# A change to a kernel

A Trainium2 kernel in Tile. Each change is traced through the code before it is run; then its result is given, and at the end why.

## The inputs

From the reference program:

~~~python
D_MODEL = 1024
BATCH = 1
SEQ = 256
DEPTH = 1
HEAD_DIM = 64
N_HEADS_FOX = 8
N_HEADS_MOBA = 8
FOX_WIDTH = N_HEADS_FOX * HEAD_DIM
MOBA_WIDTH = N_HEADS_MOBA * HEAD_DIM
MIX_WIDTH = FOX_WIDTH + MOBA_WIDTH
IN_WIDTH = 3 * FOX_WIDTH + 3 * MOBA_WIDTH + N_HEADS_FOX
Q_BLOCK = 128
MOBA_BLOCK = 256
MOBA_TOPK = 3
MOBA_Q_CHUNK = 64
NUM_BUCKETS = 32
MAX_DISTANCE = 128
N_EXPERTS = 32
TOP_K = 4
D_EXPERT = D_MODEL
SWIGLU_LIMIT = 7.0
SWIGLU_ALPHA = 1.702
EXPERT_ROW_BLOCK = 128
RMS_EPS = 1e-6
D_FF = 2816
F_GROUPS = 4
F_GROUP_CH = 128
F_WIDTH = F_GROUPS * F_GROUP_CH
DA_HEADS = 4
DA_HEAD_DIM = 64
DA_V_DIM = 2 * DA_HEAD_DIM
QK_WIDTH = DA_HEADS * 2 * DA_HEAD_DIM
V_WIDTH = DA_HEADS * DA_V_DIM
GATE_WIDTH = 2 * D_MODEL
IN_WIDTH_2 = F_WIDTH + 2 * QK_WIDTH + V_WIDTH + GATE_WIDTH
REL_BUCKETS = 32
REL_MAX_DIST = 128
NORM_EPS = 1e-6
SUBLN_EPS = 1e-5
_drawn_inputs = setup_inputs
def setup_inputs(seed=0):
    out = dict(first_inputs(seed))
    for name, value in second_inputs(seed + 1).items():
        if name != "x":
            out[name + "_2"] = value
    return out
def setup_inputs(seed=0):
    import zlib
    import numpy as np
    out = dict(_drawn_inputs(seed))
    spreads = {}
    factors = {'g_post_ffn': 3.39,
     'b_router': 2.841,
     'b_gate_up': 8.0,
     'b_down': 8.0,
     'ffn1_norm_2': 6.884,
     'mix_norm_2': 4.402,
     'lambda_q2_2': 37.52,
     'lambda_k2_2': 200.0,
     'subln_g_2': 179.325,
     'ffn2_norm_2': 29.562,
     'final_norm_2': 22.516,
     'rel_bias_2': 7.101,
     'lambda_k1_2': 4.118}
    for name, (base, spread) in spreads.items():
        noise = np.random.default_rng([zlib.crc32(name.encode()), seed]).standard_normal(out[name].shape)
        drawn = base * np.exp(spread * noise) if base else spread * noise
        out[name] = jnp.asarray(drawn.astype(out[name].dtype))
    for name, factor in factors.items():
        out[name] = (out[name] * factor).astype(out[name].dtype)
    return out
~~~

## The kernel

This version passes the check below. Parts that the changes do not touch are left out, as marked.

~~~python
import numpy as np
from contextlib import ExitStack
import concourse.bass as bass
import concourse.tile as tile
from concourse import mybir
import concourse._compat as _compat
def _quiet(msg, *args, **kwargs):
    pass
_compat.warn_once_per_call_stack = _quiet
_compat.log.warn_once_per_call_stack = _quiet
try:
    bass.log.warn_once_per_call_stack = _quiet
# ... lines 13 to 20 left out
OP = mybir.AluOpType
ET = mybir.EngineType
PSUM = bass.MemoryType.PSUM
AX = mybir.AxisListType
T, D, KD = 256, 1024, 8
NE, SL = 32, 64
# ... lines 27 to 39 left out
def _consts():
    p = np.arange(128)
    ident = np.eye(128)
    ones = np.ones((128, 128))
# ... lines 44 to 50 left out
    c1 = np.concatenate([ident, ones, iota, sel3, sel4], axis=1).astype(np.float32)
# ... lines 52 to 57 left out
    for g, (a, b) in enumerate(((0, 5), (2, 3), (1, 5), (2, 4))):
        r = slice(8 * g, 8 * g + 8)
# ... lines 60 to 78 left out
def build(tc, A, out, dbg=None):
# ... lines 80 to 85 left out
    def open_ring(n):
        cm = tc.tile_pool(name=f"ring{len(rings)}", bufs=1, reuse_waits="tile")
        rings.append({"pool": cm.__enter__(), "cm": cm, "slots": [None] * n})
# ... lines 89 to 101 left out
    ident, ones, iota, sel3 = c1[:, 0:128], c1[:, 128:256], c1[:, 256:384], c1[:, 384:416]
# ... lines 103 to 107 left out
    def add(key, src, cols=4096, parts=128):
        plan.append((key, src, cols, parts))
# ... lines 110 to 118 left out
    for e in range(NE):
# ... lines 120 to 131 left out
    plan_ffn("ffn1")
    for j in (1, 2, 3, 0):
        add(("win2", j), A["win2"][j])
    for j in (4, 5, 6, 7):
        add(("win2", j), A["win2"][j])
    add(("wf",), A["wf"])
    add(("wa",), A["wa"])
    for j in range(2):
        add(("wout2", j), A["wout2"][j])
    plan_ffn("ffn2")
    index = {it[0]: i for i, it in enumerate(plan)}
    tiles = {}
    state = {"issued": 0, "done": {}}
    first2 = index["ffn1", "gu", 0]
    last_e = index["gu", NE - 1, 0]
    second_e = index["dn", 1, 0]
    def fill():
        while state["issued"] < len(plan):
            i = state["issued"]
            key, src, cols, parts = plan[i]
            if src is None:
                state["small"]()
                state["issued"] += 1
                continue
            free = [(state["done"].get(c, 0) if c is not None else -1, r, n)
                    for r, rg in enumerate(rings[:1 if i >= first2 else 2 if i >= last_e else 4 if i >= second_e else 5])
                    for n, c in enumerate(rg["slots"]) if c is None or c in state["done"]]
            if not free:
                return
            _, r, n = min(free)
            rings[r]["slots"][n] = i
            t = rings[r]["pool"].tile([128, 4096], F32, name=f"ring{n}")
# ... lines 164 to 170 stand in the diff
    def chunk(key):
        return tiles[index[key]]
    def release(key):
        i = index[key]
        tiles.pop(i)
        state["done"][i] = len(state["done"])
        fill()
    def split(pool, src, shape, tag, bufs, pattern=None):
        hi = pool.tile(shape, F32R, name=tag + "h", bufs=bufs)
        lo = pool.tile(shape, F32R, name=tag + "l", bufs=bufs)
        nc.scalar.activation(hi, src, AF.Copy)
        nc.vector.tensor_tensor(lo, src, hi.bitcast(F32), op=OP.subtract)
        return hi, lo
    class Stream:
        def __init__(self, pool, pieces, bufs):
            self.pool, self.pieces, self.bufs = pool, pieces, bufs
            self.made, self.used, self.t = 0, 0, {}
        def _make(self, n):
            while self.made < min(n, len(self.pieces)):
                key, view, last = self.pieces[self.made]
                if key and index[key] not in tiles:
                    return
                src = view(chunk(key) if key else None)
                hi = self.pool.tile([128, 512], F32R, name="wh", bufs=self.bufs)
                lo = self.pool.tile([128, 512], F32R, name="wl", bufs=self.bufs)
                dh = hi
                dl = lo
                if len(src.shape) == 3:
                    dh = hi[:, :].rearrange("p (k n) -> p k n", k=src.shape[1])
                    dl = lo[:, :].rearrange("p (k n) -> p k n", k=src.shape[1])
                nc.scalar.activation(dh, src, AF.Copy)
                nc.vector.tensor_tensor(dl, src, dh.bitcast(F32), op=OP.subtract)
                if last:
# ... lines 204 to 210 left out
        def ahead(self, n=None):
            self._make(self.used + (self.bufs - 1 if n is None else n))
    def cols(key, kk=KD, tiles_=4):
        out_ = []
        for j in range(tiles_):
            for h in range(kk // 4):
                out_.append((key, lambda c, j=j, h=h: c.rearrange("p (k n) -> p k n", k=kk)[
                    :, 4 * h:4 * h + 4, 128 * j:128 * j + 128], j == tiles_ - 1 and h == kk // 4 - 1))
# ... lines 219 to 238 left out
    LNEXP = "natural_log_exp_and_others"
    nc.scalar.preload_act_table_set(LNEXP)
# ... lines 241 to 243 left out
    ps = fs.enter_context(tc.tile_pool(name="psa", bufs=2, space=PSUM))
    fp = ExitStack()
    pw = fp.enter_context(tc.tile_pool(name="pw", bufs=1, side="right"))
# ... lines 247 to 255 left out
    wr = keep.tile([128, KD, NE], F32, name="wr")
# ... lines 257 to 285 left out
    for c in range(2):
        p = ps.tile([128, 512], F32, name="mm")
        for i in range(4):
            nc.tensor.matmul(p[:, 128 * i:128 * i + 128], lhsT=sg[:, 4 * c + i:4 * c + i + 1].to_broadcast([128, 128]),
                             rhs=ident, start=True, stop=True, skip_group_check=True)
# ... lines 291 to 300 left out
    def ada_rows(j, r, tag="sc"):
# ... lines 302 to 308 left out
        if r == 0:
            ada_row[0] = pa.tile([128, 256], F32, name="row", bufs=1)
            nc.scalar.activation(ada_row[0], p, AF.Copy)
        else:
            nc.vector.tensor_add(ada_row[0], ada_row[0], p)
    def ada_sum(n, dst, b, row=None, tag="sc", bufs=2):
# ... lines 315 to 319 left out
        nc.vector.tensor_add(dst, pm[:, :, 0:n], b)
    def sumsq_tile(pool, pst, src, k, n=KD, eng="act"):
        sq = pool.tile([128, T], F32, name="sq", bufs=3)
        nc.scalar.activation(sq, src, AF.Square)
        nc.tensor.matmul(pst, lhsT=ones, rhs=sq, start=(k == 0), stop=(k == n - 1), skip_group_check=True)
    pss = ps.tile([128, T], F32, name="sc", bufs=2)
    for k in range(KD):
        sumsq_tile(pa, pss, xT[:, k], k)
    ada_rows(0, 0)
    def newton():
        ada_cols(0, 0, 8)
        return pa.tile([128, T], F32, name="sq", bufs=3)
    rs = rstd_of(pa, pss, D, 1e-6, newton)
# ... lines 333 to 341 left out
    ws = Stream(pw, pieces, 4)
    first = [ps.tile([128, 2, T], F32, name="vv", bufs=2) for _ in range(2)]
    first += [ps.tile([128, 2, T], F32, name="mm") for _ in range(2)]
    def first_products(n, k):
        wh, wl = ws.get()
        for j in range(4):
            s = slice(128 * j, 128 * j + 128)
# ... lines 349 to 364 left out
    def high(k):
        ht[k] = pa.tile([128, T], F32, name="sq", bufs=3)
        nc.scalar.activation(ht[k], xr[:, k], AF.Identity, bias=mod[:, k:k + 1], scale=gm[:, k:k + 1])
        nc.scalar.activation(hh[:, k], ht[k], AF.Copy)
    def low(k):
        (nc.gpsimd if k else nc.vector).tensor_tensor(hl[:, k], ht.pop(k), hh[:, k].bitcast(F32), op=OP.subtract)
    def ahead(n):
        ws.ahead(min(n, 16 - ws.used))
    P = first_products
    seq = [(normed, 0), (normed, 1), (shift, 0), (scale, 0), (high, 0), (low, 0), (ahead, 1), (scale, 1), (high, 1),
           (low, 1), (ahead, 2)]
    seq += [(normed, k) for k in range(2, 6)] + [(ahead, 4), (P, 0, 0), (normed, 6), (normed, 7)]
    for q in range(4):
# ... lines 378 to 384 left out
        seq += [(P, 0, k + 1), (P, 1, k), (P, 1, k + 1), (ahead, 4)]
# ... lines 386 to 415 left out
    def proj_tile(st, p, bh, bl, kk=KD):
        for h in range(kk // 4):
            wh, wl = st.get()
            for i in range(4):
                k = 4 * h + i
                s = slice(128 * i, 128 * i + 128)
                mm3(p, wh[:, s], wl[:, s], bh[:, k], bl[:, k], k == 0, k == kk - 1)
            st.ahead()
    def proj_tok(st, p, bh, bl, between=None):
        for k in range(KD):
# ... lines 426 to 428 left out
            for tt in range(2):
                s = slice(128 * tt, 128 * tt + 128)
                mm3(p[tt], bh[:, k, s], bl[:, k, s], wh, wl, k == 0, k == KD - 1)
            st.ahead()
        return p
    bg = keep.tile([128, 3072], BF, name="bg")
    def expert_bias(i):
        b = chunk(("bexp",)) if i < 8 else None
        s, r = zip(*((slice(384 * j, 384 * j + 384), rest[:, 384 * (j % 4):384 * (j % 4) + 384])
                     for j in (i, i - 1, i - 3)))
        if i < 8:
            nc.scalar.activation(bg[0:96, s[0]], b[0:96, s[0]], AF.Copy)
            nc.gpsimd.tensor_tensor(r[0][0:64], b[0:64, s[0]], bg[0:64, s[0]], op=OP.subtract)
        if 1 <= i < 9:
            nc.scalar.activation(bg[0:64, s[1]], r[1][0:64], AF.Copy)
# ... lines 444 to 448 left out
    def q_tile(n, j):
        p = ps.tile([128, T], F32, name="mm")
        proj_tile(ws, p, hh, hl)
        nc.scalar.activation(qT[n][:, j], p, AF.Copy, scale=0.125)
    def k_tile(n, j):
        p = ps.tile([128, T], F32, name="mm")
        proj_tile(ws, p, hh, hl)
        nc.vector.tensor_copy(kT[n][:, j], p)
    proj_out("a")
    for j in range(2):
        nc.vector.tensor_copy(kT["a"][:, 2 * j:2 * j + 2], first[2 + j])
        nc.scalar.activation(qT["a"][:, 2 * j:2 * j + 2], first[j], AF.Copy, scale=0.125)
    for j in range(4):
        nc.gpsimd.tensor_copy(wf[:, :, 8 * j:8 * j + 8], wf8)
    ws.ahead()
    pf = ps.tile([128, T], F32, name="mm")
    proj_tile(ws, pf, hh, hl)
    z = pf8.tile([32, T], F32, name="z")
    az = pa.tile([32, T], F32, name="sq", bufs=3)
# ... lines 468 to 476 left out
    def cum_of(hd):
        cum[hd] = pf8.tile([32, T], F32R, name="cumS", bufs=2)
        nc.scalar.activation(cum[hd], cum["A"], AF.Copy, scale=sel32[0:32, hd:hd + 1])
    def forget_a():
        p = ps.tile([128, 2, 32], F32, name="sc", bufs=2)
        for tt in range(2):
            nc.tensor.transpose(p[:, tt], z[:, 128 * tt:128 * tt + 128], ident[0:32, 0:32])
        nc.vector.tensor_copy(lfT, p)
    def forget_b():
        pc = ps.tile([32, T], F32, name="sc", bufs=2)
        for tt in range(2):
            nc.tensor.matmul(pc, lhsT=lfT[:, tt], rhs=tri[:, T * tt:T * tt + T], start=(tt == 0), stop=(tt == 1))
        hi = pa.tile([32, T], F32R, name="sq", bufs=3)
        lo = pa.tile([32, T], F32, name="sq", bufs=3)
        t = pa.tile([32, T], F32, name="sq", bufs=3)
        cum["A"] = pf8.tile([32, T], F32, name="z")
        nc.scalar.activation(hi, pc, AF.Copy)
# ... lines 494 to 506 left out
    for tt, p in enumerate(proj_tok(ws, [ps.tile([128, 512], F32, name="mm") for _ in range(2)], hh, hl, between)):
# ... lines 508 to 511 left out
    def scores(h):
# ... lines 513 to 521 left out
        for i, nk in enumerate((128, 256)):
            qs = slice(128 * i, 128 * i + 128)
# ... lines 524 to 528 left out
    def soft(h):
# ... lines 530 to 535 left out
        for i, (c0, c1_, b0) in enumerate(((0, 128, 128), (128, 384, 0))):
# ... lines 537 to 543 left out
    def trans(h):
        s, _ = PT[h]
        pt = ps.tile([128, 384], F32, name="pt", bufs=1)
        for i in range(3):
            nc.tensor.transpose(pt[:, 128 * i:128 * i + 128], s[:, 128 * i:128 * i + 128], ident)
        st_[h] = pa.tile([128, 384], F32, name="st", bufs=2)
        if h % 2 or h > 7:
            nc.scalar.activation(st_[h], pt, AF.Copy)
        else:
            nc.vector.tensor_copy(st_[h], pt)
    def pv(h):
# ... lines 555 to 561 left out
        o = slice(64 * (h % 2), 64 * (h % 2) + 64)
# ... lines 563 to 570 left out
    def mixT(j, tag="sc", bufs=2):
        _, mx = pmix.pop(j)
        pt = ps.tile([128, T], F32, name=tag, bufs=bufs)
        for i in range(2):
            nc.tensor.transpose(pt[:, 128 * i:128 * i + 128], mx[:, i], ident)
        nc.scalar.activation(mh[:, j], pt, AF.Copy)
        nc.vector.tensor_tensor(ml[:, j], pt, mh[:, j].bitcast(F32), op=OP.subtract)
    proj_out("b")
    for h in range(8):
# ... lines 580 to 596 left out
        if h < 2:
            for k in range(4 * h, 4 * h + 4):
                if k == 4 * h + 2:
                    soft(h)
                wh, wl = ws.get()
                for tt in range(2):
                    t_ = slice(128 * tt, 128 * tt + 128)
                    mm3(pvb[tt], hh[:, k, t_], hl[:, k, t_], wh, wl, k == 0, k == 7)
                ws.ahead()
        elif h < 4:
            q_tile("b", 2 * h - 3)
        elif h < 7:
# ... lines 609 to 629 left out
    def out_products(n):
        for _ in range(n):
            k, c, tt = units.pop(0)
            if tt == 0:
                piece[c] = ws.get()
            wh, wl = piece[c]
            s = slice(128 * tt, 128 * tt + 128)
            mm3(wacc[c, tt], mh[:, k, s], ml[:, k, s], wh, wl, k == 0, k == KD - 1)
            if tt == 1:
                ws.ahead()
# ... lines 640 to 642 left out
    def modulation():
# ... lines 644 to 648 left out
        gain_["w"] = pa.tile([128, KD, NE], F32, name="wrg")
# ... lines 650 to 652 left out
    def along(dst, col, tag="sc", bufs=2, cs=(0, 1)):
        for c in cs:
            p = ps.tile([128, 512], F32, name=tag, bufs=bufs)
            for i in range(4):
                nc.tensor.matmul(p[:, 128 * i:128 * i + 128], lhsT=col[:, 4 * c + i:4 * c + i + 1].to_broadcast(
                    [128, 128]), rhs=ident, start=True, stop=True, skip_group_check=True)
            if dst[0] is None or c and dst[1] is None:
                dst[c] = p
            elif len(dst) == 2:
                nc.scalar.activation(dst[c], p, AF.Copy)
            else:
                for i in range(2):
                    nc.scalar.activation(dst[2 * c + i], p[:, 256 * i:256 * i + 256], AF.Copy)
# ... lines 666 to 673 left out
    def logits_sum(dst, row):
        nc.tensor.matmul(dst, lhsT=row, rhs=sel3, start=True, stop=True, skip_group_check=True)
    for h in range(8, 17):
# ... lines 677 to 699 left out
        if h == 13:
            gtmb = pa.tile([128, D], F32, name="csb")
        if h in (13, 14):
            along([gtmb[:, 0:512], gtmb[:, 512:1024]], gtm, cs=(h - 13,))
        if h == 14:
            lgc = pa.tile([128, NE], F32, name="lgc")
            p = ps.tile([128, NE], F32, name="sc", bufs=2)
# ... lines 707 to 710 left out
        if h == 15:
            xt = pa.tile([128, 2, D], F32, name="qkb")
            nc.scalar.dma_start(xt, A["x"])
            lgk = keep.tile([128, KD, NE], F32, name="wr")
            xw = lgk[:, 4:6]
            p = logits_rows(slice(0, T), "sc", 2)
            r = pa.tile([128, T], F32, name="sq", bufs=3)
            nc.vector.tensor_copy(r, p)
        if h == 16:
            p = ps.tile([128, 2, NE], F32, name="sc", bufs=2)
# ... lines 721 to 744 left out
    def squares(tt, c, src):
        junk = pa.tile([128, 512], BF, name="row", bufs=1)
        nc.scalar.activation(junk, src, AF.Square, scale=1.0 / 32.0, accum_out=ssq[:, tt, c:c + 1])
    def rstd1(dst, tt):
        r, v, n = (t[:, tt:tt + 1] for t in (dst, rv, rn))
# ... lines 750 to 752 left out
    def newton(dst, tt):
        r, v, n = (t[:, tt:tt + 1] for t in (dst, rv, rn))
# ... lines 755 to 757 left out
    h2t = keep.tile([128, 2, D], F32, name="bias8")
    lg, mk = lgk[:, 0:2], lgk[:, 2:4]
    def half(c):
        return slice(512 * c, 512 * c + 512)
# ... lines 762 to 765 left out
    def turned(tt, src):
        for c in range(2):
            p = flip[tt, c] = ps.tile([128, 4, 128], F32, name=("mm", "vv")[tt], bufs=2)
            for i in range(4):
                k = 4 * c + i
                nc.tensor.transpose(p[:, i], src[:, tt, 128 * k:128 * k + 128], ident)
    def taken(tt, eng):
        for c in range(2):
            d, p = xT[:, 4 * c:4 * c + 4, 128 * tt:128 * tt + 128], flip.pop((tt, c))
            if eng[c] == "a":
                nc.scalar.activation(d, p, AF.Copy)
# ... lines 777 to 782 left out
    def gain_h2(tt):
        for i in range(4):
            s = slice(256 * i, 256 * i + 256)
            nc.gpsimd.tensor_mul(h2t[:, tt, s], xt[:, tt, s], gfb[i])
    gfb = [pa.tile([128, 256], F32, name="mix", bufs=4) for _ in range(4)]
    pl = ps.tile([128, 2, NE], F32, name="mix", bufs=1)
    posm = keep.tile([128, 2, NE], F32, name="posm")
    gate = keep.tile([128, 2, NE], F32, name="gate")
    cnt = keep.tile([1, NE + 1], I32, name="cnt")
# ... lines 792 to 795 left out
    lrow = pa.tile([128, T], F32, name="sq", bufs=3)
    def logits_of(tt):
        t = slice(128 * tt, 128 * tt + 128)
# ... lines 799 to 841 left out
    rows = [pa.tile([128, 256], F32, name="sq", bufs=3) for _ in range(2)]
    for i in range(2):
        nc.scalar.activation(rows[i], pa_[:, 256 * i:256 * i + 256], AF.Copy)
    for tt in range(2):
        nc.vector.scalar_tensor_tensor(lg[:, tt], lg[:, tt], rs2[:, tt:tt + 1], lgc, op0=OP.mult, op1=OP.add)
    m8 = pa.tile([128, 2, 8], F32, name="m8")
    lr = pa.tile([128, 2, NE], F32, name="lr")
    nm2 = keep.tile([128, 2], F32, name="nm2")
    gs = keep.tile([128, 2], F32, name="gs")
    for tt in range(2):
# ... lines 852 to 856 left out
    pp = ps.tile([128, 2, NE], F32, name="mm", bufs=2)
    nc.tensor.matmul(pp[:, 0], lhsT=strict, rhs=mk[:, 0], start=True, stop=True, skip_group_check=True)
    nc.tensor.matmul(pp[:, 1], lhsT=ones, rhs=mk[:, 0], start=True, stop=False, skip_group_check=True)
    nc.tensor.matmul(pp[:, 1], lhsT=strict, rhs=mk[:, 1], start=False, stop=True, skip_group_check=True)
    pcnt = ps.tile([1, NE], F32, name="mm", bufs=2)
    for tt in range(2):
        nc.tensor.matmul(pcnt, lhsT=ones[:, 0:1], rhs=mk[:, tt], start=(tt == 0), stop=(tt == 1))
# ... lines 864 to 868 left out
    for tt in range(2):
        nc.vector.tensor_scalar(S0[:, tt], iota[:, 0:SL], posm[:, tt, 0:1], None, op0=OP.is_equal)
    h2_rows(1)
    dump("h2t", h2t)
    nc.vector.tensor_copy(cnt[:, 0:NE], pcnt)
    nc.vector.tensor_reduce(cnt[:, NE:NE + 1], pcnt, axis=AX.X, op=OP.max)
    turned(1, xt)
    taken(1, "aa")
    dump("x1", xT)
    pm = ps.tile([128, 4, 2], F32, name="mix", bufs=1)
    for i in range(4):
        nc.tensor.matmul(pm[:, i], lhsT=rows[i // 2][:, 128 * (i % 2):128 * (i % 2) + 128], rhs=sel4[:, 0:2], start=True,
                         stop=True, skip_group_check=True)
    p = ps.tile([128, 4, 128], F32, name="pt", bufs=1)
    for tt in range(2):
        for k in range(KD):
            nc.tensor.matmul(p[:, k % 4, 64 * (k // 4):64 * (k // 4) + 64], lhsT=h2t[:, tt, 128 * k:128 * k + 128],
                             rhs=S0[:, tt], start=(tt + k == 0), stop=(tt == 1), skip_group_check=True)
    nc.vector.tensor_add(m_, pm, b_)
    nc.vector.tensor_mul(gtf, mod[:, 40:48], V("g_post_ffn"))
    dump("posm", posm)
    fa.close()
    keep2 = ctx.enter_context(tc.tile_pool(name="keep2", bufs=1, side="right", reuse_waits="tile"))
    fm = ExitStack()
    pe = fm.enter_context(tc.tile_pool(name="pe", bufs=1, side="right", reuse_waits="tile"))
    xe = pe.tile([128, 4, 128], F32, name="xe", bufs=2)
    nc.scalar.activation(xe, p, AF.Copy)
    fs.close()
    ps = fm.enter_context(tc.tile_pool(name="pse", bufs=1, space=PSUM, reuse_waits="tile"))
    big = ExitStack()
    pacc = big.enter_context(tc.tile_pool(name="pacc", bufs=1, space=PSUM, side="right", reuse_waits="tile"))
    acc2 = [pacc.tile([128, 2, T], F32, name=f"acc{i}") for i in range(4)]
    acc = [acc2[k // 2][:, k % 2] for k in range(KD)]
    sel = pe.tile([128, NE], BF, name="sel")
    nc.vector.tensor_copy(sel, sel3)
    def slots(e, r, pair=None, S=None):
        z, nb = ("z", 1) if r else ("", 2)
        po = posm[:, :, e]
        if r:
# ... lines 908 to 916 stand in the diff
            nc.vector.tensor_scalar(pair[:, tt, c], iota[:, c], po[:, tt:tt + 1], gate[:, tt, e:e + 1],
                                    op0=OP.is_equal, op1=OP.mult)
        return S, pair
    def gather(S):
        p = ps.tile([128, 512], F32, name="rot", bufs=2)
        for tt in range(2):
            for h in range(2):
                nc.tensor.matmul(p[64 * h:64 * h + 64], lhsT=S[:, tt], rhs=h2t[:, tt, 512 * h:512 * h + 512],
                                 start=(tt == 0), stop=(tt == 1), skip_group_check=True)
        x = pe.tile([128, 512], F32, name="glu", bufs=1)
        nc.scalar.activation(x, p, AF.Copy)
# ... lines 928 to 939 stand in the diff
        nc.sync.dma_start(w, src)
        return w
    def gate_up(e, xe, r=0, hook=None):
        pg = ps.tile([128, 512], F32, name="h", bufs=2)
        pl_ = ps.tile([128, 512], F32, name="h", bufs=2)
# ... lines 945 to 958 stand in the diff
                        wk = w[:, kk, 1024 * i:1024 * i + 1024]
                    x = xe[:, k % 4, 64 * (k // 4):64 * (k // 4) + 64]
                    for hf in range(2):
                        nc.tensor.matmul(p[64 * hf:64 * hf + 64], lhsT=x, rhs=wk[:, 512 * hf:512 * hf + 512],
                                         start=False, stop=(k == KD - 1), skip_group_check=True)
            if hook:
                hook(j)
        g = pe.tile([128, 512], F32, name="glu", bufs=1)
# ... lines 967 to 976 stand in the diff
        for j in range(4):
# ... lines 978 to 984 stand in the diff
        lse = sel[0:96, e:e + 1].to_broadcast([96, SL])
        for oh_ in range(2):
            c = 2048 + 512 * oh_
            nc.tensor.matmul(py[64 * oh_:64 * oh_ + 64], lhsT=lse, rhs=bg[0:96, c:c + 512], start=True, stop=False,
                             skip_group_check=True)
        for c in range(2):
            w = None if r else chunk(("dn", e, c)).rearrange("p (k f) -> p k f", k=4)
            for j in range(4):
                if r:
                    wk = again(A["w_down"][e, 512 * c + 128 * j:512 * c + 128 * j + 128, :])
                else:
                    wk = w[:, j]
                for oh_ in range(2):
                    nc.tensor.matmul(py[64 * oh_:64 * oh_ + 64], lhsT=at[:, j, 64 * c:64 * c + 64],
                                     rhs=wk[:, 512 * oh_:512 * oh_ + 512], start=False, stop=(c == 1 and j == 3),
                                     skip_group_check=True)
        if r:
# ... lines 1002 to 1017 stand in the diff
            for oh_ in range(2):
                nc.tensor.matmul(acc[4 * oh_ + dd], lhsT=y[64 * oh_:64 * oh_ + 64, 128 * dd:128 * dd + 128],
                                 rhs=s[64 * oh_:64 * oh_ + 64, :], start=False, stop=False, skip_group_check=True)
    def slots_q(e, n, shape, tag, g=None):
        po = pe.tile([128, 2], F32, name="poz", bufs=1)
        nc.vector.tensor_scalar(po, posm[:, :, e], -64.0, None, op0=OP.add)
        S = pe.tile(shape, F32, name=tag, bufs=1)
        for tt in range(2):
            nc.vector.tensor_scalar(S[:, tt, 0:32 * n].rearrange("p (g s) -> p g s", g=n),
                                    iota[:, None, 0:32].to_broadcast([128, n, 32]), po[:, tt:tt + 1],
                                    None if g is None else gate[:, tt, e:e + 1], op0=OP.is_equal,
                                    **({} if g is None else {"op1": OP.mult}))
        return S
    def gather_q(e, xe, p):
        S = slots_q(e, 1, [128, 2, SL], "Sz")
        for tt in range(2):
            for g in range(4):
                nc.tensor.matmul(p[32 * g:32 * g + 32, 0], lhsT=S[:, tt, 0:32], rhs=h2t[:, tt, T * g:T * g + T],
                                 start=(tt == 0), stop=(tt == 1), skip_group_check=True)
        x = pe.tile([128, T], F32, name="SgTz", bufs=1)
        nc.scalar.activation(x, p[:, 0], AF.Copy)
        for c in range(2):
            nc.tensor.transpose(p[:, 1, 128 * c:128 * c + 128], x[:, 128 * c:128 * c + 128], ident)
        nc.scalar.activation(xe, p[:, 1], AF.Copy)
    def gate_up_q(e, xe, p, ks):
        lse = sel[0:96, e:e + 1].to_broadcast([96, 32])
        for k in ks:
            w = chunk(("gu", e, max(k, 0) // 2)).rearrange("p (k f) -> p k f", k=2)
            for g in range(4):
                c = slice(512 * g, 512 * g + 512)
                if k < 0:
                    nc.tensor.matmul(p[32 * g:32 * g + 32], lhsT=lse, rhs=bg[0:96, c], start=True, stop=False,
                                     skip_group_check=True)
                else:
                    x = 128 * (k % 2) + 32 * (k // 2)
                    nc.tensor.matmul(p[32 * g:32 * g + 32], lhsT=xe[:, x:x + 32], rhs=w[:, k % 2, c], start=False,
                                     stop=(k == KD - 1), skip_group_check=True)
    def act_q(p, l):
        g = pe.tile([128, 512], F32, name="glu", bufs=1)[0:64]
        nc.vector.tensor_scalar(g, p[0:64], 7.0, None, op0=OP.min)
        s = pe.tile([128, 512], F32, name="sig", bufs=1)[0:64]
# ... lines 1059 to 1062 left out
    def down_q(e, l):
        p = ps.tile([128, 4, 64], F32, name="rot", bufs=2)
        for j in range(4):
            nc.tensor.transpose(p[:, j], l[:, 128 * j:128 * j + 128], ident[0:64, 0:64])
        at = pe.tile([128, 4, 64], F32, name="aTq")
        nc.scalar.activation(at, p, AF.Copy)
        st = sgT(slots_q(e, 4, [128, 2, 128], "Sgz", 1), 1)
# ... lines 1070 to 1074 left out
        for j in range(4):
            for o in range(2):
                for c in range(2):
                    w = chunk(("dn", e, c)).rearrange("p (k f) -> p k f", k=4)
                    g = 64 * o + 32 * c
                    nc.tensor.matmul(p[g:g + 32], lhsT=at[:, j, 32 * c:32 * c + 32],
# ... lines 1081 to 1083 left out
        nc.scalar.activation(y, p, AF.Copy)
# ... lines 1085 to 1087 left out
    def buckets():
# ... lines 1089 to 1093 left out
        def hl(t, shape, nm):
            parts = []
            for i, (op, by) in enumerate(((OP.arith_shift_right, 12), (OP.bitwise_and, 4095))):
                ti = pl8.tile([128, 512], I32, name="aTz")[:, 0:shape[1]]
                nc.vector.tensor_scalar(ti, t, by, None, op0=op)
                if nm == "pk":
                    tf = pe.tile([128, 512], F32, name=("sig", "lin")[i], bufs=1)[:, 0:T]
                else:
                    tf = pl8.tile(shape, F32, name=nm + str(i))
                nc.vector.tensor_copy(tf, ti)
                parts.append(tf)
# ... lines 1105 to 1108 left out
        rel = pe.tile([128, 2, T], F32, name="glu", bufs=1)
# ... lines 1110 to 1134 left out
    def ffn_pieces(n):
        gu_, dn_ = [], []
        for t in range(NFF):
            gu_.append([((n, "gu", t // 2), lambda c, t=t, i=i, h=h: c.rearrange("p (k n) -> p k n", k=KD)[
                :, 4 * h:4 * h + 4, 256 * i + 128 * (t % 2):256 * i + 128 * (t % 2) + 128],
                t % 2 == 1 and i == 1 and h == 1) for i in range(2) for h in range(2)])
            dn_.append([((n, "dn", t // 4), lambda c, t=t, h=h: c[:, 1024 * (t % 4) + 512 * h:
# ... lines 1142 to 1156 left out
        for tt in range(2):
# ... lines 1158 to 1161 left out
        for tt in range(2):
# ... lines 1163 to 1165 left out
    S, Sg = slots(0, 0, None, S0)
    for i in range(4):
        nc.vector.memset(acc2[i], 0.0)
    pend = None
    fw = ExitStack()
    for e in range(NE):
# ... lines 1172 to 1175 left out
        if e == NE - 1:
            close_ring()
            close_ring()
            pws = fw.enter_context(tc.tile_pool(name="pws", bufs=1, reuse_waits="tile"))
            ws = Stream(pws, pieces, 8)
        nxt = slots(e + 1, 0, Sg) if e + 1 < NE else None
        v = nc.values_load(cnt[0:1, e:e + 1], engines=[ET.PE, ET.Activation, ET.DVE], min_val=0, max_val=T,
                           skip_runtime_bounds_check_because="a count of at most 256 tokens")
        xq = pe.tile([128, T], F32, name="xq")
        lq = pe.tile([64, 512], F32, name="lq")
        ahead = {}
        def further(ks):
            with tc.If(v > SL):
                if ks[0] < 0:
                    gather_q(e, xq, ahead["gq"])
                gate_up_q(e, xq, ahead["pq"], ks)
                if ks[-1] == KD - 1:
                    act_q(ahead["pq"], lq)
        def hook(j):
            if j == 1 and nxt and e > 2:
                ahead["x"] = gather(nxt[0])
            if j == 2 and nxt and e > 2:
                ahead["xe"] = gatherT(ahead["x"])
            if j == (2 if e > 2 else 0):
                ahead["gq"] = ps.tile([128, 2, T], F32, name="rot", bufs=2)
                ahead["pq"] = ps.tile([128, 512], F32, name="rot", bufs=2)
            if e > 2 and j == 2:
                further(range(-1, 6))
                for c in range(3):
                    release(("gu", e, c))
            if e < 3 and j < 3:
                further(range(-1 if j == 0 else 2 * j, 2 * j + 2))
                release(("gu", e, j))
        a = gate_up(e, xe, 0, hook)
        further(range(6, 8))
        release(("gu", e, 3))
        if e < 3:
# ... lines 1213 to 1226 stand in the diff
            release(("dn", e, j))
        if nxt:
            Sg = nxt[1]
        for _ in range(2):
            if steps and e >= 2:
                steps.pop(0)()
    full = [ET.PE, ET.Activation, ET.DVE, ET.SP]
    why = "a count of at most 256 tokens"
    v = nc.values_load(cnt[0:1, NE:NE + 1], engines=full, min_val=0, max_val=T, skip_runtime_bounds_check_because=why)
    with tc.If(v > 32 + SL):
        for e in range(NE):
            v = nc.values_load(cnt[0:1, e:e + 1], engines=full, min_val=0, max_val=T,
                               skip_runtime_bounds_check_because=why)
            with ExitStack() as st:
                for r in range(1, 4):
                    st.enter_context(tc.If(v > 32 + SL * r))
# ... lines 1243 to 1263 stand in the diff
    nc.scalar.activation(rs_y, v, AF.Ln)
    nc.scalar.activation(rs_y, rs_y, AF.Exp, scale=-0.5)
    dump("bias2", bias2)
    fm.close()
    fb = ExitStack()
    pb2 = fb.enter_context(tc.tile_pool(name="pb2", bufs=1, side="right", reuse_waits="tile"))
    pg = fb.enter_context(tc.tile_pool(name="pg", bufs=1, space=PSUM, reuse_waits="tile"))
    def begin(xh, xl, g, make_x, add):
        sums = None
        p = [pg.tile([128, 2, T], F32, name="gu", bufs=3) for _ in range(2)]
        pss = pg.tile([128, T], F32, name="ss", bufs=1)
        w = []
        def products(k):
            if k % 4 == 0:
                w[:] = [ws.get() for _ in range(4)]
            s = slice(128 * (k % 4), 128 * (k % 4) + 128)
            for t in range(4):
                mm3(p[t // 2][:, t % 2], w[t][0][:, s], w[t][1][:, s], xh[:, k], xl[:, k], k == 0 and t % 2 == 0,
                    k == KD - 1)
# ... lines 1283 to 1288 stand in the diff
                    nc.scalar.activation(sq, xT[:, k - 1:k + 1], AF.Square)
            if k > 1:
                nc.vector.scalar_tensor_tensor(xl[:, k - 2], xT[:, k - 2], V(g, k - 2), xh[:, k - 2].bitcast(F32),
                                               op0=OP.mult, op1=OP.subtract)
            if k < KD and k % 2 and add:
                if k > 1:
                    nc.vector.tensor_add(sq, sq, sums)
                sums = sq
# ... lines 1297 to 1306 stand in the diff
            for k in range(KD):
                products(k)
                if k in (3, 5):
                    ws.ahead(4)
            for i in range(2):
                nc.tensor.matmul(pss, lhsT=ones, rhs=sums[:, i], start=(i == 0), stop=(i == 1), skip_group_check=True)
        nc.scalar.preload_act_table_set(LNEXP)
        r = rstd_of(pb2, pss, D, 1e-6)
        ws.ahead()
        return p, r
    pf_now = None
    def half_down(pd, k):
        nc.vector.scalar_tensor_tensor(xT[:, k], pd[k], 0.5, xT[:, k], op0=OP.mult, op1=OP.add)
    def ffn(n, g, make_x, add):
        nonlocal pf_now
        fx = ExitStack()
        pf_now = pf_ = fx.enter_context(tc.tile_pool(name="pf" + n, bufs=1, side="right", reuse_waits="tile"))
        xhl = rings[1]["pool"].tile([128, 4096], F32R, name="ring0")
        xh, xl = (xhl[:, i:i + 2048].rearrange("p (k t) -> p k t", k=KD) for i in (0, 2048))
        first, r = begin(xh, xl, g, make_x, add)
        big.close()
        pd = big.enter_context(tc.tile_pool(name="pd" + n, bufs=1, space=PSUM, side="right",
                                            reuse_waits="tile"))
        pd = [pd.tile([128, 2, T], F32, name=f"pd{i}") for i in range(4)]
        pd = [pd[j // 2][:, j % 2] for j in range(KD)]
        act = {}
        def gu(t):
            p = pg.tile([128, 2, T], F32, name="gu", bufs=3)
            for i in range(2):
                proj_tile(ws, p[:, i], xh, xl)
            evac(t, p)
        def evac(t, p):
# ... lines 1339 to 1344 left out
        def dn(ts):
            for h in range(2):
                w = [ws.get() for _ in ts]
                if len(ts) > 1 and h == 1:
                    ws.ahead(6)
                for i in range(4):
                    j = 4 * h + i
                    c = slice(128 * i, 128 * i + 128)
                    for t, (wh, wl) in zip(ts, w):
                        mm3(pd[j], wh[:, c], wl[:, c], *act[t], t == 0 and j % 2 == 0, t == NFF - 1)
                if len(ts) == 1:
                    ws.ahead()
# ... lines 1357 to 1364 left out
    def mixer(make_x):
# ... lines 1366 to 1387 left out
        held = [rings[1]["pool"].tile([128, 4096], F32, name=f"ring{i}") for i in range(2)]
        q2, k2 = (held[0][:, i:i + 1024].rearrange("p (j t) -> p j t", j=4) for i in (0, 1024))
        v2, u2 = (held[0][:, i:i + 1024].rearrange("p (j t) -> p j t", j=2) for i in (2048, 3072))
        sig = held[1][:, :].rearrange("p (k i t) -> p k i t", k=KD, i=2)
        def pt(evac):
            p = pg.tile([128, 2, T], F32, name="gu", bufs=3)[:, 0]
            proj_tile(ws, p, xh, xl)
            evac(p)
        def ptok(dst):
            p = [pg.tile([128, 512], F32, name="gu", bufs=3) for _ in range(2)]
            for tt, p in enumerate(proj_tok(ws, p, xh, xl)):
                nc.scalar.activation(dst[:, tt], p, AF.Copy, scale=rt[:, tt:tt + 1])
# ... lines 1400 to 1402 left out
        def sc2(h, qt):
# ... lines 1404 to 1410 left out
            for m in range(2):
# ... lines 1412 to 1415 left out
                pr.append(s)
# ... lines 1417 to 1424 left out
        def pa(h):
            p = ps_.tile([128, 2, T], F32, name="at", bufs=1)
            for qt in range(2):
                a = att.pop((h, qt))
                for kt in range(2):
                    nc.tensor.transpose(p[:, kt, 128 * qt:128 * qt + 128], a[:, 128 * kt:128 * kt + 128], ident)
            at_[h] = pmx.tile([128, 2, T], F32, name="atT", bufs=2)
            nc.scalar.activation(at_[h], p, AF.Copy)
        def pb(h):
            at = at_.pop(h)
            po = ps_.tile([128, T], F32, name="ot", bufs=1)
            for kt in range(2):
                nc.tensor.matmul(po, lhsT=v2[:, kt, 128 * h:128 * h + 128], rhs=at[:, kt], start=(kt == 0),
                                 stop=(kt == 1), skip_group_check=True)
            sq = pb2.tile([128, 2, T], F32, name="sq", bufs=2)[:, 0]
            nc.scalar.activation(sq, po, AF.Square)
            o = pmx.tile([128, T], F32, name="o", bufs=2)
            nc.vector.tensor_scalar(o, po, sub, None, op0=OP.mult)
            o_[h] = (o, sq)
        def pc(h):
            o, sq = o_.pop(h)
            po = pg.tile([128, T], F32, name="ss", bufs=1)
            nc.tensor.matmul(po, lhsT=ones, rhs=sq, start=True, stop=True, skip_group_check=True)
            ro = rstd_of(pmx, po, 128, 1e-5)
            nc.vector.tensor_mul(o, o, ro)
            nc.scalar.activation(oh[:, h], o, AF.Copy)
# ... lines 1451 to 1453 left out
        def fa(g):
            c = dft
            p = ps_.tile([128, 2, T], F32, name="at", bufs=1)
# ... lines 1457 to 1462 left out
            nc.scalar.activation(at_[g], p, AF.Copy)
        def fb(g):
# ... lines 1465 to 1469 left out
            nc.scalar.activation(yh[:, g], po, AF.Copy)
# ... lines 1471 to 1473 left out
        def gate(j):
            side, nt = j // 8, j % 8
            pt(lambda p: nc.vector.tensor_mul(sig[:, nt, side], p, r))
        def sigmoid(j):
            nc.scalar.activation(sig[:, j % 8, j // 8], sig[:, j % 8, j // 8], AF.Sigmoid)
# ... lines 1479 to 1484 left out
        prt = ps_.tile([128, 2, T], F32, name="at", bufs=1)
        for tt in range(2):
            nc.tensor.transpose(prt[:, tt, 0:128], r[:, 128 * tt:128 * tt + 128], ident)
# ... lines 1488 to 1509 left out
        def split_merged(nt):
            m = ms[nt]
            nc.scalar.activation(gh[:, nt], m[:, 0], AF.Copy)
            nc.gpsimd.tensor_tensor(gl[:, nt], m[:, 0], gh[:, nt].bitcast(F32), op=OP.subtract)
        for nt in range(KD):
            p = pg.tile([128, 2, T], F32, name="gu", bufs=3)
            proj_tile(ws, p[:, 0], yh, yl, 4)
            proj_tile(ws, p[:, 1], oh, ol, 4)
            m = pmx.tile([128, 2, T], F32, name="atT", bufs=2)
            nc.vector.tensor_tensor(m, p, sig[:, nt], op=OP.mult)
            (nc.vector if nt == KD - 1 else nc.gpsimd).tensor_add(m[:, 0], m[:, 0], m[:, 1])
            ms.append(m)
# ... lines 1522 to 1527 left out
    def post_moe(k):
# ... lines 1529 to 1531 left out
        nc.vector.scalar_tensor_tensor(t, acc[k], gtf[:, k:k + 1], rs_y, op0=OP.mult, op1=OP.mult)
# ... lines 1533 to 1536 left out
    def out_proj(k):
        if k == 0:
            pp = [pg.tile([128, 2, T], F32, name="gu", bufs=3) for _ in range(2)]
            for t in range(4):
                po[t] = pp[t // 2][:, t % 2]
                wh, wl = ws.get()
                for i in range(4):
                    s = slice(128 * i, 128 * i + 128)
                    mm3(po[t], wh[:, s], wl[:, s], gh[:, i], gl[:, i], i == 0 and t % 2 == 0, False)
                ws.ahead()
        if k < 4:
            wh, wl = ws.get()
            for i in range(4):
                s = slice(128 * i, 128 * i + 128)
                mm3(po[k], wh[:, s], wl[:, s], gh[:, 4 + i], gl[:, 4 + i], False, i == 3)
            ws.ahead()
        else:
            po[k] = pg.tile([128, 2, T], F32, name="gu", bufs=3)[:, 0]
            proj_tile(ws, po[k], gh, gl)
        nc.vector.tensor_add(xT[:, k], po[k], xT[:, k])
    pd = ffn("ffn2", "ffn2_norm_2", out_proj, True)
    nc.scalar.preload_act_table_set(LNEXP)
    sums = None
    xg = pb2.tile([128, KD, T], F32, name="big_h")
    for k in range(KD):
        half_down(pd, k)
        if k % 2:
            sq = pb2.tile([128, 2, T], F32, name="sq", bufs=2)
            nc.scalar.activation(sq, xT[:, k - 1:k + 1], AF.Square)
            if k > 1:
                nc.vector.tensor_add(sq, sq, sums)
            sums = sq
    pss = pg.tile([128, T], F32, name="ss", bufs=1)
    for i in range(2):
        nc.tensor.matmul(pss, lhsT=ones, rhs=sums[:, i], start=(i == 0), stop=(i == 1), skip_group_check=True)
    for k in range(KD):
        nc.scalar.activation(xg[:, k], xT[:, k], AF.Copy, scale=V("final_norm_2", k))
    rs = rstd_of(pb2, pss, D, 1e-6, lambda: pb2.tile([128, 2, T], F32, name="sq", bufs=2)[:, 0])
# ... lines 1575 to 1583 left out
def _colchunks(w, n=512):
    K, N = w.shape
# ... lines 1586 to 1591 left out
def _layout(inp):
    f = {k: np.asarray(v) for k, v in inp.items()}
    a = {}
    a["x"] = np.ascontiguousarray(f["x"][0].reshape(2, 128, D).transpose(1, 0, 2))
# ... lines 1596 to 1607 left out
    w = f["w_ada"][0].reshape(D, 48, 128)
# ... lines 1609 to 1618 left out
    a["wout"] = np.ascontiguousarray(f["w_out"][0].reshape(2, 4, 128, D).transpose(0, 2, 1, 3)).reshape(2, 128, 4096)
    a["rel_bias"] = np.ascontiguousarray(f["rel_bias"])
    a["w_router"] = np.ascontiguousarray(f["w_router"][0].reshape(KD, 128, NE).transpose(1, 0, 2))
# ... lines 1622 to 1626 left out
    for n in ("ffn1", "ffn2"):
        g = f[n + "_wg_2"][0].reshape(D, 11, 1, 256)
        u = f[n + "_wu_2"][0].reshape(D, 11, 1, 256)
        a[n + "_gu"] = _colchunks(np.concatenate([g, u], axis=2).reshape(D, 2 * FF))
# ... lines 1631 to 1636 left out
def kernel(**inputs):
# ... lines 1638 to 1641 left out
    args = {n[3:]: nc.dram_tensor(n, v.shape, mybir.dt.from_np(v.dtype), kind="ExternalInput").ap()
# ... lines 1643 to 1648 left out
    return np.ascontiguousarray(got.reshape(D, T).T).reshape(1, T, D)
~~~

## The check

Each version is built for the chip and then run in the instruction-level simulator with its race detector on. The run must end, and the outputs must be finite and agree with the reference within bounds. A version can fail by a data race, a semaphore race, a deadlock, NaN or inf, wrong values, a read of memory that it has not written, or a refusal by the build. The simulator fills memory that was never written with NaN and refuses most reads of bytes that still belong to an earlier tile. Tile gives a tile its slot at its first write; tiles of one tag take their slots in the order in which the code first writes them, while other ready work may be reordered; a deadlock over slots is found when the kernel is built.

## Change 1, to the kernel above

~~~diff
--- before.py
+++ after.py
@@ -164,7 +164,11 @@
             dst = t[0:parts, 0:cols]
             if len(src.shape) == 3:
                 dst = dst.rearrange("p (k f) -> p k f", k=src.shape[1])
-            if i >= 6:
+            if i in (last_e + 3, last_e + 5):
+                n = src.shape[1] // 2
+                nc.sync.dma_start(dst[:, 0:n], src[:, 0:n])
+                nc.sync.dma_start(dst[:, n:], src[:, n:])
+            elif i >= 6:
                 nc.sync.dma_start(dst, src)
             tiles[i] = t
             state["issued"] += 1
@@ -908,9 +912,10 @@
             po = pe.tile([128, 2], F32, name="poz")
             nc.vector.tensor_scalar(po, posm[:, :, e], float(-(32 + SL * r)), None, op0=OP.add)
         made, S = S, pe.tile([128, 2, SL], F32, name="S" + z, bufs=nb) if S is None else S
-        if r or e % 2 == 0:
+        alone = r or e == NE - 1
+        if alone or e % 2 == 0:
             pair = pe.tile([128, 2, 128], F32, name="Sg" + z, bufs=nb)
-        c = slice(0, 128) if r else slice(SL * (e % 2), SL * (e % 2) + SL)
+        c = slice(0, 128) if alone else slice(SL * (e % 2), SL * (e % 2) + SL)
         for tt in range(2):
             if made is None:
                 nc.vector.tensor_scalar(S[:, tt], iota[:, 0:SL], po[:, tt:tt + 1], None, op0=OP.is_equal)
@@ -928,12 +933,12 @@
         return x
     def gatherT(x, r=0):
         return actT(x, pl8.tile([128, 4, 128], F32, name="xez") if r else pe.tile([128, 4, 128], F32, name="xe", bufs=2))
-    def sgT(Sg, r=0):
+    def sgT(Sg, r=0, n=128):
         p = ps.tile([128, T], F32, name="rot", bufs=2)
         for tt in range(2):
-            nc.tensor.transpose(p[:, 128 * tt:128 * tt + 128], Sg[:, tt], ident)
+            nc.tensor.transpose(p[0:n, 128 * tt:128 * tt + 128], Sg[:, tt, 0:n], ident)
         s = pe.tile([128, T], F32, name="SgT" + ("z" if r else ""), bufs=1)
-        nc.scalar.activation(s, p, AF.Copy)
+        nc.scalar.activation(s[0:n], p[0:n], AF.Copy)
         return s
     def again(src):
         w = pl8.tile([128, D], F32, name="wz", bufs=1)
@@ -945,14 +950,15 @@
         lse = sel[0:96, e:e + 1].to_broadcast([96, SL])
         for j in range(4):
             w = None if r else chunk(("gu", e, j)).rearrange("p (k f) -> p k f", k=2)
-            for i, p in enumerate((pg, pl_)):
-                if j == 0:
+            if j == 0:
+                for i, p in enumerate((pg, pl_)):
                     for hf in range(2):
                         c = 1024 * i + 512 * hf
                         nc.tensor.matmul(p[64 * hf:64 * hf + 64], lhsT=lse, rhs=bg[0:96, c:c + 512], start=True,
                                          stop=False, skip_group_check=True)
-                for kk in range(2):
-                    k = 2 * j + kk
+            for kk in range(2):
+                k = 2 * j + kk
+                for i, p in enumerate((pg, pl_)):
                     if r:
                         wk = again(A["w_gate_up"][e, 128 * k:128 * k + 128, 1024 * i:1024 * i + 1024])
                     else:
@@ -967,10 +973,11 @@
         nc.vector.tensor_scalar(g, pg, 7.0, None, op0=OP.min)
         s = pe.tile([128, 512], F32, name="sig", bufs=1)
         nc.scalar.activation(s, g, AF.Sigmoid, scale=1.702)
+        nc.vector.tensor_mul(s, g, s)
         l = pe.tile([128, 512], F32, name="yz" if r else "lin", bufs=1)
-        nc.vector.tensor_scalar(l, pl_, 7.0, -7.0, op0=OP.min, op1=OP.max)
-        nc.vector.scalar_tensor_tensor(l, l, 1.0, g, op0=OP.add, op1=OP.mult)
-        nc.vector.tensor_mul(l, l, s)
+        for c in (slice(0, 256), slice(256, 512)):
+            nc.vector.tensor_scalar(l[:, c], pl_[:, c], 7.0, -7.0, op0=OP.min, op1=OP.max)
+            nc.vector.scalar_tensor_tensor(l[:, c], l[:, c], 1.0, s[:, c], op0=OP.add, op1=OP.mult)
         return l
     def actT(a, t=None):
         p = ps.tile([128, 4, 128], F32, name="rot", bufs=2)
@@ -978,7 +985,8 @@
             nc.tensor.transpose(p[:, j], a[:, 128 * j:128 * j + 128], ident)
         if t is None:
             t = pe.tile([128, 4, 128], F32, name="aT", bufs=1)
-        nc.scalar.activation(t, p, AF.Copy)
+        for j in (0, 2):
+            nc.scalar.activation(t[:, j:j + 2], p[:, j:j + 2], AF.Copy)
         return t
     def down(e, at, r=0):
         py = ps.tile([128, 512], F32, name="h", bufs=2)
@@ -1002,16 +1010,21 @@
             y = pe.tile([128, 512], F32, name="yz", bufs=1)
             nc.scalar.activation(y, py, AF.Copy)
             return y
+        if e == NE - 1:
+            y = pe.tile([128, D], F32, name="y", bufs=1)
+            nc.scalar.activation(y[:, 0:256], py[:, 0:256], AF.Copy)
+            nc.vector.tensor_copy(y[:, 256:512], py[:, 256:512])
+            return y
         if e % 2 == 0:
             pair["y"] = pe.tile([128, D], F32, name="y", bufs=1)
         o = 64 * (e % 2)
         nc.scalar.activation(pair["y"][o:o + 64, 0:512], py[0:64], AF.Copy)
         nc.vector.tensor_copy(pair["y"][o:o + 64, 512:1024], py[64:128])
     pair = {}
-    def combine2(s):
+    def combine2(s, n=128):
         y = pair["y"]
         for k in range(KD):
-            nc.tensor.matmul(acc[k], lhsT=y[:, 128 * k:128 * k + 128], rhs=s, start=False, stop=False,
+            nc.tensor.matmul(acc[k], lhsT=y[0:n, 128 * k:128 * k + 128], rhs=s[0:n], start=False, stop=False,
                              skip_group_check=True)
     def combine(y, s):
         for dd in range(4):
@@ -1213,14 +1226,18 @@
             ahead["x"] = gather(nxt[0])
         xe = ahead.get("xe")
         if pend is not None:
-            combine2(pend)
+            combine2(pend, 64 if e == NE - 1 else 128)
             pend = None
         if e % 2:
             pend = sgT(Sg)
+        elif e == NE - 2:
+            pend = sgT(Sg, 0, 64)
+        if e == NE - 1:
+            nc.scalar.preload_act_table_set(LNEXP)
         at = actT(a)
         if e < 3:
             xe = gatherT(ahead["x"])
-        down(e, at)
+        last = down(e, at)
         with tc.If(v > SL):
             combine(*down_q(e, lq))
         for j in range(2):
@@ -1243,21 +1260,23 @@
                     S, Sz = slots(e, r)
                     az = actT(gate_up(e, gatherT(gather(S), r), r), pl8.tile([128, 512], F32, name="aTz")[:, :].rearrange("p (a b) -> p a b", a=4))
                     combine(down(e, az, r), sgT(Sz, r))
-    nc.scalar.preload_act_table_set(LNEXP)
     pss = ps.tile([128, T], F32, name="rot", bufs=2)
     sums = []
-    for k in range(KD):
-        nc.tensor.matmul(acc[k], lhsT=pair["y"][:, 128 * k:128 * k + 128], rhs=pend, start=False, stop=True,
-                         skip_group_check=True)
-        if k % 2:
-            sq = pe.tile([128, 2, T], F32, name="xe", bufs=2)
-            nc.scalar.activation(sq, acc2[k // 2], AF.Square)
-            if k > 1:
-                nc.vector.tensor_add(sq, sq, sums)
-            sums = sq
-    for i in range(2):
-        nc.tensor.matmul(pss, lhsT=ones, rhs=sums[:, i], start=(i == 0), stop=(i == 1), skip_group_check=True)
-    ws.ahead()
+    for dd in range(4):
+        for h in range(2):
+            nc.tensor.matmul(acc[4 * h + dd], lhsT=last[64 * h:64 * h + 64, 128 * dd:128 * dd + 128],
+                             rhs=pend[64 * h:64 * h + 64, :], start=False, stop=True, skip_group_check=True)
+        if dd % 2:
+            for i in (dd // 2, 2 + dd // 2):
+                sq = pe.tile([128, 512], F32, name=("sig", "xe", "glu", "xe")[i], bufs=1 + i % 2)[:, :].rearrange(
+                    "p (i t) -> p i t", i=2)
+                nc.scalar.activation(sq, acc2[i], AF.Square)
+                sums.append(sq)
+    for n, sq in enumerate(sums):
+        for i in range(2):
+            nc.tensor.matmul(pss, lhsT=ones, rhs=sq[:, i], start=(n + i == 0), stop=(n + i == 4),
+                             skip_group_check=True)
+    ws.ahead(3)
     rs_y = keep.tile([128, KD, T], F32, name="bias8")[:, 0]
     v = pe.tile([128, 512], F32, name="lin", bufs=1)[:, 0:T]
     nc.vector.tensor_scalar(v, pss, 1.0 / D, 1e-6, op0=OP.mult, op1=OP.add)
@@ -1283,6 +1302,8 @@
         for k in range(KD + 2):
             if k < KD:
                 make_x(k)
+                if not add and k in (1, 3, 4):
+                    ws.ahead({1: 4, 3: 2, 4: 4}[k])
                 nc.scalar.activation(xh[:, k], xT[:, k], AF.Copy, scale=V(g, k))
                 if k % 2:
                     sq = pb2.tile([128, 2, T], F32, name="sq", bufs=2)
@@ -1297,10 +1318,12 @@
             if not add:
                 if k > 1:
                     products(k - 2)
-                if k % 2 and k < KD:
+                if k % 2 and k > 1:
                     for i in range(2):
-                        nc.tensor.matmul(pss, lhsT=ones, rhs=sq[:, i], start=(k + i == 1), stop=(k + i == KD),
+                        nc.tensor.matmul(pss, lhsT=ones, rhs=sums[:, i], start=(k + i == 3), stop=(k + i == KD + 2),
                                          skip_group_check=True)
+                if k % 2:
+                    sums = sq
                 if k in (5, 7):
                     ws.ahead(4)
         if add:
~~~

### Trace

1. Inventory, in diff order.
- `fill`: plan items `last_e + 3` and `last_e + 5` load by two DMAs on `nc.sync`, split on dim 1.
- `slots`: expert 31 gets its own "Sg" tile (bufs 2) with columns 0:128 written.
- `sgT`: width `n`; PSUM "rot", SBUF "SgT".
- `gate_up`: loops swapped to `kk` outside `i`; activation algebra reordered, tags "glu", "sig", "lin".
- `actT`: evacuation in two ACT halves.
- `down`: for e = 31, "y" is filled as [128, 0:512] by ACT and DVE and returned.
- `combine2`: row count `n`.
- Loop: `combine2` with 64, extra `sgT` at e = 30, LNEXP preload moved up, `last`.
- Tail: eight K=64 matmuls into `acc`, squares in "sig", "xe", "glu", eight `pss` matmuls, `ws.ahead(3)`.
- `begin`: extra `ws.ahead` calls; the sum matmuls run one pair late.

2. DMA split. The chunk views use k=2 for "gu" and k=4 for "dn". With a 3-D `src`, n is 1 or 2, and `dst[:, 0:n]` with `dst[:, n:]` covers everything disjointly. A 2-D `src` would be halved by columns just as well. The plan lines that fix these offsets are left out, but either shape gives full coverage. Both DMAs write one tile, and a reader depends on the DMA that fills what it reads.

3. Does expert 31's wide "Sg" hold the right thing? `pair[:, tt, c]` compares `iota[:, 0:128]` with `po`. In the passing code an odd expert used `iota[:, 64:128]` against the same unshifted `posm` and needed slots 0..63 there, while `S` uses `iota[:, 0:SL]`. So iota repeats with period 64, and columns 0:64 and 64:128 both become the slot matrix of expert 31. That is the duplicated form which `combine` consumes through `s[64 * oh_:64 * oh_ + 64, :]`. All 256 columns (two tt) are written before `sgT(Sg)` transposes them.

4. "Sg" slots, by hand. Sg28 is made in iteration 27 and last read by `sgT` in iteration 29. Sg30 is made in iteration 29, in the slot of Sg26, whose last read was in 27. Sg31 is made at the start of iteration 30 in the slot of Sg28, already read out. Two live tiles, two buffers; no cycle.

5. Sg30 now has columns 64:128 unwritten. Is anything reading them? At e = 30, `sgT(Sg, 0, 64)` transposes `Sg[:, tt, 0:64]` to `p[0:64, ...]`, and ACT copies `s[0:n], p[0:n]`. `combine2(pend, 64)` at e = 31 takes `y[0:64, ...]` and `s[0:64]`. `down(30)` wrote `pair["y"][0:64]` with o = 0, all 1024 columns. Nothing touches rows 64:128. The transpose has 128 input partitions with the 128 identity and gives 64 output partitions, which is legal.

6. "SgT" and "y" have one buffer each. Iteration 30: `combine2(pend, 128)` reads SgT29 and y28, then SgT30 and y30 are written. Iteration 31: `combine2(pend, 64)` reads SgT30 and y30, then `sgT(Sg)` and `down` write SgT31 and the last y. Every reader precedes the next writer in code. The conditional `combine(*down_q(...))` and the r-loop use "SgTz" and "yz" in the printed code; `y` in `down_q` is on a hidden line, but "y" was already live across it for even experts.

7. `gate_up`: at j = 0 the four bias matmuls use `start=True`, each on its own bank and 64-partition half; products follow with `start=False`. The k order per bank is still 0..7, with stop at k = 7. `again` in the r form makes one "wz" per (kk, i), each read before the next. The algebra (l+1)·(g·sigmoid) equals the old product up to rounding. Both column halves of `l` are written.

8. `actT`: the first ACT half reads columns that share a bank with transposes still to come. PSUM page of the Trainium skill: two engines on one bank and quadrant collide. Tile serializes same-bank accesses of two engines within a tensor, and all four transposes come first in code, so both copies wait for them.

9. `down(31)`: ACT reads `py[:, 0:256]` and DVE reads `py[:, 256:512]`, with the same quadrants and bank, where the old pair split by partitions. The Trainium skill's PSUM page says that even two reads collide here. The accesses belong to one tensor, and the bank tracking orders any same-bank pair of two engines, reads included; `pb` has just such an ACT and DVE pair on `po`. They run in turn.

10. Row tiles. `combine2` with n = 64 writes all four acc banks from rows 0:63, and the tail writes acc[4..7] from rows 64:127. Between them on TensorE lie the transposes of `sgT` and `actT` and the products of `down`; those products wait for ACT's copy into "aT", which waited for the `actT` transposes coded after `combine2`, so TensorE then knows `combine2` complete. Within the tail, h = 0 touches acc2[0..1] and h = 1 touches acc2[2..3], never one bank from two row tiles.

11. Tail indices. py row 64·oh + s, column c holds output 512·oh + c, so `last[64h.., 128dd..]` goes to acc[4h+dd]: correct. After dd = 1, acc2[0] and acc2[2] are complete; after dd = 3, acc2[1] and acc2[3]. Tags: i=0 "sig"/1, i=2 "glu"/1, i=1 and 3 "xe"/2, all four live together without sharing a slot. In the `pss` group n+i is 0 only at the first and 4 only at the last (n=3, i=1). `v` stays in "lin", free of these.

12. The LNEXP preload now precedes the conditional r-loop, whose `gate_up` uses Sigmoid. Could Ln then run under the wrong set? The ScalarE page of the Trainium skill says that a back-end pass puts a load before each activation that needs one. So the preload decides cost, and Ln after the block is covered.

13. `begin`, not add. k=1: sums = sq1. k=3: sq3 is written, the matmul reads sq1, start at 3+0. k=5: sq5 takes the slot of sq1, the matmul reads sq3. k=7: sq7 takes that of sq3, the matmul reads sq5. k=9: no new square, the matmul reads sq7, stop at 9+1 = 10 = KD+2. All four pairs are counted once, with two live buffers. Whether `post_moe` uses "sq" for `t` is on a left-out line.

14. Stream, 8 buffers: `ahead(3)` makes 3; k=1 makes 4; `products(0)` at k=2 uses 4; k=3 raises made to 6, k=4 to 8. At k=7, used is 8 and made goes to 12, over pieces 0..3, finished by `products(3)` at k=5. No tile waits on a later reader.

15. Weighing: no fault was found. The riskiest new access is the ACT and DVE read of one `py` bank by columns, closed by the bank-level ordering within a tensor. Next is the half-written Sg30, closed by `Sg[:, tt, 0:n]` and `s[0:n]`. Residual risk lies in hidden lines such as `post_moe` and the expert plan. The forecast is a pass.

Verdict before the run: it passes the check (chance of passing: 87 in 100).

### Result

The version passed the check.

## Why change 1 passed

A near version deadlocked:

~~~text
DeadlockException: Deadlock detected!
Tile wh_25850 (needed by I-25852, InstActivation from kernel.py::205) is waiting for a slot of tag 'wh' (without tag= or offset=, a tile's tag is its name) of pool 'pws' (bufs=8); all of that tag's slots are held by wh_25767, wh_25771, wh_25775, wh_25806, wh_25832, wh_25836, wh_25840, wh_25844.
Tile ring0_26079 (needed by I-26080, InstDMACopy from kernel.py::172) is waiting for a slot of tag 'ring0' (without tag= or offset=, a tile's tag is its name) of pool 'ring0' (bufs=1); all of that tag's slots are held by ring0_9896.
If the tiles on a line above must be live at the same time, raise bufs= for their tag or give some of them another tag.
[cut]
~~~

From that version to this one:

~~~diff
--- before.py
+++ after.py
@@ -1303,6 +1303,6 @@
             if k < KD:
                 make_x(k)
-                if not add and k in (1, 3, 5):
-                    ws.ahead(4 + k // 2)
+                if not add and k in (1, 3, 4):
+                    ws.ahead({1: 4, 3: 2, 4: 4}[k])
                 nc.scalar.activation(xh[:, k], xT[:, k], AF.Copy, scale=V(g, k))
                 if k % 2:
~~~

The easiest place to break is the early filling of `ws`, `Stream(pws, pieces, 8)`, in `begin`. `products` takes four pieces when `k % 4 == 0`, and those four are read until `products(3)`, which `products(k - 2)` issues at k=5.

The near version differs only in the `ws.ahead` calls. After `ws.ahead(3)` three pieces exist, and k=1 makes the fourth. At k=3 `used` is 4, so `ws.ahead(4 + k // 2)` asks for nine. The message matches: slots held by wh_25767, wh_25771, wh_25775, then wh_25806, then wh_25832 to wh_25844 (four), with wh_25850 waiting as the ninth. Its slot comes free only after `products(3)`, and that needs `xh[:, 3]`, an ACT copy coded after the waiting activation I-25852. This ACT ordering is the likely closing of the cycle; the message does not name it. Why ring0_9896 is still held is not shown; the ring0_26079 line is likely a consequence.

With `{1: 4, 3: 2, 4: 4}` the counts are 4, 6, 8, never above `bufs`. The `ws.ahead(4)` at k=5 adds none, and at k=7 pieces 9 to 12 follow readers already issued. The deciding rule, a slot held until its last reader, is Tile's; the message shows the held slots, not their readers.

On a chip. No chip run of this version is shown, and a pass in the simulator leaves that open.

The trace in hindsight. The forecast was right. Step 14 decided it: the recount gives 3, 4, 6, 8, then 12 at k=7, with `products(3)` issued at k=5. It did not say that a count of nine at k=3 would jam, but it tested the right bound.

Step 8 has one false phrase: "share a bank with transposes still to come". All four transposes precede both copies in code, as its own last sentence says. The other recounted numbers hold, including start at 3 and stop at 10 in step 13.

Step 2 rested on left-out plan lines, step 3 inferred iota's period from the passing code, step 6 left `down_q`'s `y` open, and step 13 left `post_moe` open. The pass settles these for the simulator only.

To carry over. When a change makes weight pieces earlier inside a loop, count pieces made against the tag's `bufs` at each trip, and check that the reader freeing the oldest slot does not depend on work coded after the new piece.
